# A change to a kernel

A Trainium2 kernel in Tile. Each change is traced through the code before it is run; then its result is given, and at the end why.

## The inputs

From the reference program:

~~~python
D_MODEL = 1024
BATCH = 1
SEQ = 512
DEPTH = 1
DEC_BATCH = 1
DEC_SEQ = 256
PAST_LEN = 128
DA_HEADS = 4
DA_HEAD_DIM = 64
DA_V_DIM = 2 * DA_HEAD_DIM
DA_WIDTH = DA_HEADS * DA_V_DIM
Q_BLOCK = 128
T5_BUCKETS = 32
T5_MAX_DIST = 128
GRID_W = 64
NA_HEADS = 8
NA_HEAD_DIM = 64
NA_WIDTH = NA_HEADS * NA_HEAD_DIM
NA_ROWS_MAX = 8
NA_COLS = 16
SPLIT_SIZES = (
    DA_HEADS * 2 * DA_HEAD_DIM,
    DA_HEADS * 2 * DA_HEAD_DIM,
    DA_WIDTH,
    DA_WIDTH,
    NA_WIDTH,
    NA_WIDTH,
    NA_WIDTH,
    NA_WIDTH,
    2 * D_MODEL,
)
IN_WIDTH = 4 * DA_WIDTH + 4 * NA_WIDTH + 2 * D_MODEL
NORM_EPS = 1e-6
SUBLN_EPS = 1e-5
kernel_name = "gated_diffattn_natten_encoder"
_drawn_inputs = setup_inputs
def setup_inputs(seed: int = 0) -> dict:
    key = jax.random.key(seed)
    ks = jax.random.split(key, 15)
    def nrm(k, shape, scale):
        return jax.random.normal(k, shape, jnp.float32) * scale
    return {
        "x_prompt": nrm(ks[0], (BATCH, SEQ, D_MODEL), 1.0),
        "x_sample": nrm(ks[1], (DEC_BATCH, DEC_SEQ, D_MODEL), 1.0),
        "t5_rel_bias": nrm(ks[2], (T5_BUCKETS, DA_HEADS), 0.5),
        "pre_norm_w": 1.0 + nrm(ks[3], (DEPTH, D_MODEL), 0.05),
        "post_norm_w": 1.0 + nrm(ks[4], (DEPTH, D_MODEL), 0.05),
        "w_in": nrm(ks[5], (DEPTH, D_MODEL, IN_WIDTH), D_MODEL ** -0.5),
        "lambda_q1": nrm(ks[6], (DEPTH, DA_HEAD_DIM), 0.1),
        "lambda_k1": nrm(ks[7], (DEPTH, DA_HEAD_DIM), 0.1),
        "lambda_q2": nrm(ks[8], (DEPTH, DA_HEAD_DIM), 0.1),
        "lambda_k2": nrm(ks[9], (DEPTH, DA_HEAD_DIM), 0.1),
        "subln_w": 1.0 + nrm(ks[10], (DEPTH, DA_V_DIM), 0.05),
        "na_rpb": nrm(ks[11], (DEPTH, NA_HEADS, 2 * NA_ROWS_MAX - 1, 2 * NA_COLS - 1), 0.5),
        "w_o_diff": nrm(ks[12], (DEPTH, DA_WIDTH, D_MODEL), DA_WIDTH ** -0.5),
        "w_o_na": nrm(ks[13], (DEPTH, NA_WIDTH, D_MODEL), NA_WIDTH ** -0.5),
        "w_out": nrm(ks[14], (DEPTH, D_MODEL, D_MODEL), D_MODEL ** -0.5),
    }
def setup_inputs(seed=0):
    import zlib
    import numpy as np
    out = dict(_drawn_inputs(seed))
    spreads = {}
    factors = {'lambda_q1': 3.009, 'lambda_k2': 8.0}
    for name, (base, spread) in spreads.items():
        noise = np.random.default_rng([zlib.crc32(name.encode()), seed]).standard_normal(out[name].shape)
        drawn = base * np.exp(spread * noise) if base else spread * noise
        out[name] = jnp.asarray(drawn.astype(out[name].dtype))
    for name, factor in factors.items():
        out[name] = (out[name] * factor).astype(out[name].dtype)
    return out
~~~

## The kernel

This version passes the check below.

~~~python
from contextlib import ExitStack
import numpy as np
import concourse.bass as bass
import concourse.tile as tile
from concourse import mybir
from concourse.bass_utils import run_bass_kernel_spmd
from concourse.masks import make_identity
F32 = mybir.dt.float32
F32R = mybir.dt.float32r
BF16 = mybir.dt.bfloat16
AF = mybir.ActivationFunctionType
ALU = mybir.AluOpType
P = 128
D = 1024
KT = 8
NP, NS = 512, 256
NT = NP + NS
TT = NT // P
HN = NT // 2
MASKED = -1.0e30
WARM = 9
LAT = dict(st=6.5, tv=2.0, vo=7.0, ss=2.0, s2=4.0, ks=9.0)
def _bucket(rel):
    n = abs(rel)
    b = n if n < 8 else 8 + sum(n >= s for s in (12, 16, 23, 32, 46, 64, 91))
    return b + (16 if rel > 0 else 0)
def _bias_tables(t5, rpb):
    def grid(shape):
        return [a.reshape(-1) for a in np.indices(shape)]
    a = []
    for rows, far in ((8, 48), (4, 32)):
        cq, rq = (x[:, None] for x in grid((P // rows, rows)))
        j, rk = grid((64 + far, rows))
        rel = (rk - rq) * 64 + j - far - cq
        a.append(np.moveaxis(t5[np.vectorize(_bucket)(rel)], -1, 0))
    b = np.full((8, P, 4, 256), MASKED, np.float32)
    def put(kind, own, dr, dc):
        for h in range(8):
            b[h, :, kind][own] = rpb[h][dr[own] + 7, dc[own] + 15]
    def wide(q, k):
        return np.broadcast_arrays(*[x[:, None] for x in q], *[x[None, :] for x in k])
    ci, rq, cj, rk = wide(grid((16, 8)), grid((32, 8)))
    put(0, (cj >= ci) & (cj < ci + 16), rk - rq, cj - ci - 8)
    e, ci, rq, f, cj, rk = wide(grid((2, 8, 8)), grid((2, 16, 8)))
    put(1, e == f, rk - rq, cj + 48 * f - ci - 56 * e)
    for t in range(2):
        ci, rq, cj, rk = wide(grid((32, 4)), grid((64, 4)))
        ci = ci + 32 * t
        start = np.clip(ci - 8, 0, 48)
        put(2 + t, (cj >= start) & (cj < start + 16), rk - rq, cj - ci)
    b = b.reshape(4, 2, P, 4, 256).transpose(0, 2, 3, 1, 4)
    return np.concatenate(a, axis=2), b.reshape(4, P, 2048)
def _ap(t, off, dims):
    return bass.AP(tensor=t.tensor, offset=t.offset + off, ap=[t.ap[0]] + dims)
def encoder(ctx, tc, xT, x_p, x_s, wv, wt, wo, wout, pre_w, post_w, subln, biasA, biasB,
            lams, y_p, y_s):
    nc = tc.nc
    def mm(*a, **k):
        return tc.keep_in_program_order(nc.tensor.matmul(*a, **k))
    def transpose(*a):
        return tc.keep_in_program_order(nc.tensor.transpose(*a))
    def pool(name, stack=ctx, side="left", **kw):
        return stack.enter_context(tc.tile_pool(name=name, side=side, **kw))
    const = pool("const", bufs=1)
    wpool = pool("wpool", bufs=3)
    hT_ctx = ctx.enter_context(ExitStack())
    hpool = pool("hpool", hT_ctx, bufs=1)
    vB_ctx = ctx.enter_context(ExitStack())
    vBpool = pool("vBpool", vB_ctx, bufs=1)
    vA_ctx = ctx.enter_context(ExitStack())
    vApool = pool("vApool", vA_ctx, bufs=1)
    dps = pool("dps", bufs=4, space=bass.MemoryType.PSUM)
    sps = pool("sps", bufs=2, space=bass.MemoryType.PSUM)
    tps = pool("tps", bufs=2, space=bass.MemoryType.PSUM)
    dpool = pool("dram", bufs=1, space=bass.MemoryType.DRAM)
    def dense_tile(nm):
        return dps.tile([P, 512], F32, tag="d", name=nm)
    def sc_tile(nm):
        return sps.tile([P, 512], F32, tag="s", name=nm)
    def tp_tile(nm):
        return tps.tile([P, 512], F32, tag="t", name=nm)
    prew = const.tile([P, KT], F32, name="prew")
    nc.sync.dma_start(prew, pre_w)
    st = ctx.enter_context(ExitStack())
    spool = pool("start", st, side="right", bufs=1)
    warm = spool.tile([P, 512], BF16, name="warm")
    nc.vector.memset(warm, 0.0)
    warm_ps = tp_tile("warm_ps")
    for _ in range(WARM):
        mm(warm_ps, warm[:, 0:P], warm, start=True, stop=True)
    warm_s = const.tile([P, 1], F32, name="warm_s")
    nc.scalar.copy(warm_s, warm[:, 0:1])
    ident = const.tile([P, P], F32, name="ident")
    make_identity(nc, ident)
    mhalf = const.tile([P, TT], F32, name="mhalf")
    nc.vector.memset(mhalf, -0.5)
    def load_raw(src, nm):
        raw = wpool.tile([P, 512], F32, tag="raw", bufs=6, name=nm)
        nc.sync.dma_start(raw, src)
        return raw
    def split(raw, nm, dst=None, bufs=3):
        hi = (dst or wpool).tile([P, 512], F32R, tag="hi", bufs=bufs, name=nm + "h")
        lo = (dst or wpool).tile([P, 512], F32R, tag="lo", bufs=bufs, name=nm + "l")
        split_to(hi, lo, raw)
        return hi, lo
    def load_w(src, nm, dst=None, bufs=3):
        return split(load_raw(src, nm), nm, dst, bufs)
    def split_to(hi, lo, src):
        nc.scalar.copy(hi, src)
        nc.vector.tensor_tensor(lo, src, hi.bitcast(F32), ALU.subtract)
    def tok_rows(xp, xs, j):
        if j < 4:
            return bass.AP(tensor=xp.tensor, offset=xp.offset + 16 * j * D,
                           ap=[[D, 16], [64 * D, 8], [1, D]])
        return bass.AP(tensor=xs.tensor, offset=xs.offset + 32 * (j - 4) * D,
                       ap=[[D, 32], [64 * D, 4], [1, D]])
    xk = [spool.tile([P, NT], F32, name=f"x{k}") for k in range(KT)]
    def sp_dma(*a):
        tc.keep_in_program_order(nc.sync.dma_start(*a))
    def start_loads(k):
        first = slice(0, NT if k else NT // 2)
        sp_dma(xk[k][:, first], xT[:, k, first])
        raws[k] = wpool.tile([P, 512], F32, tag="raw", bufs=6, name=f"wv{k}")
        if k < 2:
            nc.scalar.dma_start(raws[k], wv[k])
        else:
            sp_dma(raws[k], wv[k])
        if k == 0:
            sp_dma(xk[k][:, NT // 2:], xT[:, k, NT // 2:])
        if k >= 2:
            xn.append(spool.tile([P, D], F32, tag="xn", bufs=3, name=f"xn{k}"))
            sp_dma(xn[-1], tok_rows(x_p, x_s, k - 2))
    raws, xn = {}, []
    for k in range(4):
        start_loads(k)
    vA = [vApool.tile([P, 512], F32, name=f"vA{j}") for j in range(TT)]
    vB = [vBpool.tile([P, 512], F32, name=f"vB{j}") for j in range(TT)]
    ssq = spool.tile([P, TT], F32, name="ssq")
    rstd = const.tile([P, TT], F32, name="rstd")
    xp_hl = []
    def h_pair(tag, nm, n=NT):
        return (hpool.tile([P, n], F32R, tag="h" + tag, name="h" + nm),
                hpool.tile([P, n], F32R, tag="l" + tag, name="l" + nm))
    def xprep(k):
        hi, lo = h_pair(f"{k}", f"p{k}")
        xp_hl.append((hi, lo))
        n = NT if k else NT // 2
        for f in [slice(a, a + n) for a in range(0, NT, n)]:
            nc.scalar.activation(hi[:, f], xk[k][:, f], AF.Copy, scale=prew[:, k:k + 1])
            nc.vector.scalar_tensor_tensor(lo[:, f], xk[k][:, f], prew[:, k:k + 1],
                                           hi[:, f].bitcast(F32), ALU.mult, ALU.subtract)
    def v_psum(nm):
        return [dense_tile(f"{nm}d{i}") for i in range(4)] + [sc_tile(f"{nm}s{i}") for i in range(2)]
    def n_mms(out, xh, xl, whi, wlo, first, last, by_part=False):
        terms = ((xh, whi, first, False), (xh, wlo, False, False), (xl, whi, False, last))
        todo = [(j, o, t) for j, o in out for t in range(3)]
        for j, o, t in sorted(todo, key=lambda x: x[2]) if by_part else todo:
            x, w, a, z = terms[t]
            mm(o, x[:, j * P:(j + 1) * P], w, start=a, stop=z)
    def rstd_rows():
        ms = spool.tile([P, TT], F32, name="ms")
        nc.vector.tensor_scalar(ms, ssq, 1.0 / D, 1e-6, ALU.mult, ALU.add)
        nc.gpsimd.tensor_tensor(rstd, ms, mhalf, ALU.pow)
        ones = spool.tile([P, P], F32, name="ones")
        nc.vector.memset(ones, 1.0)
        diag = spool.tile([P, TT, P], F32, tag="ty", bufs=4, name="diag")
        rp = [tp_tile("rp0"), tp_tile("rp1")]
        for j in range(TT):
            nc.vector.tensor_scalar(diag[:, j], ident, rstd[:, j:j + 1], None, ALU.mult)
            mm(rp[j // 4][:, (j % 4) * P:(j % 4 + 1) * P], ones, diag[:, j],
               start=True, stop=True)
        nc.vector.tensor_copy(rb[:, 0:NP], rp[0])
        nc.vector.tensor_copy(rb[:, NP:NT], rp[1][:, 0:NS])
    va_ps = v_psum("va")
    rb = spool.tile([P, NT], F32, name="rb")
    for k in range(KT):
        xprep(k)
        w = split(raws[k], f"wv{k}")
        if k + 4 < KT:
            start_loads(k + 4)
        if k >= 2:
            nc.scalar.activation(xn[k - 2], xn[k - 2], AF.Square, accum_out=ssq[:, k - 2:k - 1])
        if k == 4:
            sub8 = const.tile([P, 1], F32, name="sub8")
            nc.sync.dma_start(sub8, subln)
            lv = spool.tile([P, 4, 64], F32, name="lv")
            nc.sync.dma_start(lv, bass.AP(tensor=lams.tensor, offset=lams.offset,
                                          ap=[[0, P], [64, 4], [1, 64]]))
        outs = list(enumerate(va_ps))
        for o in (outs[:3], outs[3:]) if k == KT - 1 else (outs,):
            n_mms(o, *xp_hl[k], *w, k == 0, k == KT - 1, k == 0)
            if len(o) == 3 and o[0][0] == 0:
                rstd_rows()
    def v_out(dst, ps):
        for j in range(TT):
            if j % 2:
                nc.vector.tensor_scalar(dst[j], ps[j], rstd[:, j:j + 1], None, ALU.mult)
            else:
                nc.scalar.activation(dst[j], ps[j], AF.Copy, scale=rstd[:, j:j + 1])
    v_out(vA, va_ps)
    X, Y, Z = [None] * KT, [None] * 4, [None] * 4
    N1, N2 = slice(0, HN), slice(HN, NT)
    def sub(eng, o, a, b):
        eng.tensor_tensor(o, a, b, ALU.subtract)
    tys = [None] * 4
    def new_split(d, i, nm, src):
        d[i] = h_pair(f"{nm}{i}", f"{nm}{i}_", src.shape[1])
        split_to(*d[i], src)
    def h_diffs(k):
        ha, hb = xk[k], xk[k + 4]
        ty = tys[k] = spool.tile([P, NT], F32, tag="ty", bufs=4, name=f"ty{k}")
        nc.vector.scalar_tensor_tensor(ha, ha, prew[:, k:k + 1], rb, ALU.mult, ALU.mult)
        sub(nc.vector, ty[:, N1], ha[:, N2], ha[:, N1])
        nc.vector.scalar_tensor_tensor(hb, hb, prew[:, k + 4:k + 5], rb, ALU.mult, ALU.mult)
        sub(nc.vector, ty[:, N2], hb[:, N2], ty[:, N1])
        new_split(Y, k, "y", ty)
    def h_first(k):
        X[k] = h_pair(f"{k}", f"{k}_")
        split_to(*[t[:, N1] for t in X[k]], xk[k][:, N1])
    def h_rest():
        for k in range(4):
            new_split(X, k + 4, "", xk[k + 4])
        for k in range(4):
            tz = spool.tile([P, HN], F32, tag="tz", bufs=2, name=f"tz{k}")
            sub(nc.vector, tz, xk[k + 4][:, N2], xk[k][:, N2])
            new_split(Z, k, "z", tz)
        for k in range(4):
            t4 = xk[k][:, N2]
            sub(nc.vector, t4, xk[k + 4][:, N1], tys[k][:, N2])
            split_to(*[t[:, N2] for t in X[k]], t4)
    nc.vector.tensor_scalar(sub8, sub8, 0.8, None, ALU.mult)
    vb_ps = v_psum("vb")
    for n, k in enumerate((0, 4, 1, 5, 2, 6, 3, 7)):
        w = load_w(wv[KT + k], f"wv{KT + k}")
        n_mms(list(enumerate(vb_ps)), *xp_hl[k], *w, n == 0, n == KT - 1)
        if k < 4:
            h_diffs(k)
        else:
            h_first(k - 4)
    v_out(vB, vb_ps)
    h_rest()
    def blocks(X, Y, Z):
        return {
            "B11": lambda k: [t[:, N1] for t in X[k]], "T4": lambda k: [t[:, N2] for t in X[k]],
            "B21": lambda k: [t[:, N1] for t in X[k + 4]],
            "B22": lambda k: [t[:, N2] for t in X[k + 4]],
            "T1": lambda k: [t[:, N1] for t in Y[k]], "T2": lambda k: [t[:, N2] for t in Y[k]],
            "T3": lambda k: Z[k],
        }
    hblk = blocks(X, Y, Z)
    lsum = const.tile([P, 2], F32, name="lsum")
    for i in range(2):
        nc.vector.tensor_tensor(lv[:, 2 * i], lv[:, 2 * i], lv[:, 2 * i + 1], ALU.mult)
        nc.vector.tensor_reduce(lsum[:, i:i + 1], lv[:, 2 * i], mybir.AxisListType.X, ALU.add)
    nc.scalar.activation(lsum, lsum, AF.Exp)
    nlam = const.tile([P, 1], F32, name="nlam")
    nc.vector.tensor_tensor(nlam, lsum[:, 1:2], lsum[:, 0:1], ALU.subtract)
    nc.vector.tensor_scalar(nlam, nlam, 0.2, None, ALU.subtract)
    st.close()
    com = ctx.enter_context(ExitStack())
    cpool = pool("cpool", com, side="right", bufs=2)
    stk = pool("stk", com, side="right", bufs=8)
    ppool = pool("ppool", com, side="right", bufs=5)
    ptpool = pool("ptpool", com, side="right", bufs=2)
    small = pool("small", com, side="right", bufs=4)
    tabpool = pool("tabpool", com, side="right", bufs=2)
    zd = [dpool.tile([P, NT], F32, name=f"zd{k}") for k in range(KT)]
    od = [dpool.tile([P, NT], F32, name=f"od{k}") for k in range(KT)]
    gd = [dpool.tile([P, NT], F32, name=f"gd{k}") for k in range(2 * KT)]
    rows_of = (slice(0, 64), slice(64, P))
    def stack_tiles(nm):
        return tuple(stk.tile([P, NT], F32R, tag="stk", name=nm + a) for a in "hl")
    def make_q(ts, src, n):
        hi, lo = ts[0][:, n], ts[1][:, n]
        nc.scalar.activation(hi, src, AF.Copy, scale=0.125)
        nc.vector.scalar_tensor_tensor(lo, src, 0.125, hi.bitcast(F32), ALU.mult, ALU.subtract)
    def make_k(ts, src, n):
        split_to(ts[0][:, n], ts[1][:, n], src)
    def score_mms(outs, q, k, qsl, ksl):
        for a, b, first, last in ((0, 0, True, False), (0, 1, False, False), (1, 0, False, True)):
            for m, o in enumerate(outs):
                mm(o, qsl(q[a][rows_of[m]]), ksl(k[b][rows_of[m]]), start=first, stop=last)
    def w_blocks(ia, ib, nm):
        a1, a2, b1, b2 = [load_raw(wt[n, :, s * 512:(s + 1) * 512], f"{nm}{n}{s}")
                          for n in (ia, ib) for s in range(2)]
        s1, s2, s4 = [wpool.tile([P, 512], F32, tag="sum", name=f"{nm}s{i}") for i in (1, 2, 4)]
        nc.gpsimd.tensor_tensor(s1, b1, b2, ALU.add)
        nc.gpsimd.tensor_tensor(s2, s1, a1, ALU.subtract)
        nc.gpsimd.tensor_tensor(b1, a1, b1, ALU.subtract)
        nc.gpsimd.tensor_tensor(s4, a2, s2, ALU.subtract)
        return {"A11": a1, "A12": a2, "A22": b2, "S1": s1, "S2": s2, "S3": b1, "S4": s4}
    def product(ps, w, h, first, nm):
        whi, wlo = split(w, nm)
        more = dict(skip_group_check=not first)
        for k in range(4):
            wh, wl = whi[:, k * P:(k + 1) * P], wlo[:, k * P:(k + 1) * P]
            rh, rl = hblk[h](k)
            mm(ps, wh, rh, start=first and k == 0, stop=False, **more)
            mm(ps, wh, rl, start=False, stop=False, **more)
            mm(ps, wl, rh, start=False, stop=k == 3, **more)
            yield 0.49
    held = []
    def pair(ia, ib, nm, use):
        w = w_blocks(ia, ib, nm)
        def bank(i):
            return dense_tile(f"{nm}x{i}")[:, 0:HN]
        def so_far(t, x):
            m = cpool.tile([P, HN], F32, tag=t, name=f"{nm}{t}")
            nc.scalar.copy(m, x)
            return m
        def add(o, x):
            nc.vector.tensor_tensor(o, o, x, ALU.add)
        x1 = bank(1)
        yield from product(x1, w["A11"], "B11", True, nm + "p1")
        m1 = so_far("m1", x1)
        if held:
            yield from held.pop()()
        x3 = bank(3)
        yield from product(x3, w["S1"], "T1", True, nm + "p5")
        m5 = so_far("m5", x3)
        yield from product(x1, w["S2"], "T2", False, nm + "p6")
        u2 = so_far("u2", x1)
        x2 = bank(2)
        yield from product(x2, w["A12"], "B21", True, nm + "p2")
        add(m1, x2)
        use(0, 0, m1)
        yield from product(x1, w["S3"], "T3", False, nm + "p7")
        add(m5, x1)
        use(1, 1, m5)
        yield from product(x3, w["S4"], "B22", False, nm + "p3")
        add(u2, x3)
        use(0, 1, u2)
        def tail():
            yield from product(x1, w["A22"], "T4", False, nm + "p4")
            yield from use(1, 0, x1) or ()
        held.append(tail)
    halves = (N1, N2)
    def qk_pair(kind, i, ia):
        nm = f"{kind}{i}"
        qs, ks = stack_tiles(f"q{nm}"), stack_tiles(f"k{nm}")
        def use(tile_, half, src):
            (make_k if tile_ else make_q)(ks if tile_ else qs, src, halves[half])
            if (tile_, half) == (1, 0):
                val[kind + "q", i], val[kind + "k", i] = qs, ks
                return [(kind + "k", i)]
        yield from pair(ia, ia + 1, nm, use)
    def spill_pair(ia, ib, da, db, nm):
        def use(tile_, half, src):
            if (tile_, half) == (1, 0):
                t = cpool.tile([P, HN], F32, tag="c21", bufs=1, name=f"{nm}c21")
                nc.scalar.copy(t, src)
                src = t
            nc.sync.dma_start((db if tile_ else da)[:, halves[half]], src)
        yield from pair(ia, ib, nm, use)
    def bias_table(kind, n):
        src = (biasA if kind == "A" else biasB)[n]
        t = tabpool.tile([P, 2048], F32, tag="tab", name=f"tab{kind}{n}")
        nc.sync.dma_start(t[:, 0:src.shape[1]], src)
        val["tab" + kind, n] = t
    def a_bias(h, gi, i):
        t = val["tabA", h]
        off, rows, far, cols = ((0, 8, 48, 16), (896, 4, 32, 32))[gi]
        a = off + (far - cols * i) * rows
        return t[:, a:a + 64 * rows].rearrange("p (c r) -> p c r", r=rows)
    def a_group(h, t0, nq, rows, gi):
        nk = nq * P
        x = {}
        key = ("A", h, t0)
        def banks(i):
            nm = f"{h}_{t0}_{i}"
            both = [sc_tile(f"sc{nm}{m}") for m in range(2)]
            for n in range(512 // nk):
                f = slice(n * nk, (n + 1) * nk)
                q0 = t0 + (i + n) * P
                x["sc", i + n] = [sc[:, f] for sc in both]
                score_mms(x["sc", i + n], val["Aq", h], val["Ak", h],
                          lambda t: t[:, q0:q0 + P], lambda t: t[:, t0:t0 + nk])
        def scores(i):
            if nk == 512 or i == 0:
                banks(i)
                for n in range(512 // nk):
                    soft(i + n)
                return (512 // nk) * 3.4 * nk / 2400
            return 0.0
        def soft(i):
            nm = f"{h}_{t0}_{i}"
            b = a_bias(h, gi, i)
            if i == 0:
                x["linv"] = small.tile([P, 4, 2], F32, tag="linv", name=f"linv{h}_{t0}")
                x["ss"] = small.tile([P, 4], F32, tag="ss", name=f"ss{h}_{t0}")
            linv = x["linv"]
            pm = []
            st_ = small.tile([P, 4], F32, tag="st", name=f"st{nm}")
            for m, sc in enumerate(x["sc", i]):
                p = ppool.tile([P, 512], F32, tag="p", name=f"p{nm}{m}")
                nc.vector.tensor_tensor_reduce(
                    out=p[:, 0:nk].rearrange("p (c r) -> p c r", r=rows),
                    in0=sc.rearrange("p (c r) -> p c r", r=rows), in1=b, scale=-1.0,
                    scalar=3.0e38, op0=ALU.add, op1=ALU.min, accum_out=st_[:, m:m + 1])
                nc.scalar.activation(p[:, 0:nk], p[:, 0:nk], AF.Exp, bias=st_[:, m:m + 1],
                                     scale=-1.0, accum_out=st_[:, 2 + m:3 + m])
                pm.append(p)
            nc.vector.reciprocal(linv[:, i], st_[:, 2:4])
            cf = small.tile([P, 1], F32, tag="cf", name=f"cf{nm}")
            nc.vector.tensor_scalar(cf, linv[:, i, 1:2], st_[:, 2:3], nlam, ALU.mult, ALU.mult)
            nc.vector.scalar_tensor_tensor(pm[0][:, 0:nk], pm[1][:, 0:nk], cf, pm[0][:, 0:nk],
                                           ALU.mult, ALU.add)
            x["p", i] = pm[0]
        def turn(i):
            nm = f"{h}_{t0}_{i}"
            pt = tp_tile(f"pt{nm}")
            for k in range(nq):
                transpose(pt[:, k * P:(k + 1) * P], x["p", i][:, k * P:(k + 1) * P], ident)
            pT = ptpool.tile([P, 512], F32, tag="pT", name=f"pT{nm}")
            nc.scalar.copy(pT[:, 0:nk], pt[:, 0:nk])
            x["t", i] = pT
            return nq * 0.109
        def pv(i):
            nm = f"{h}_{t0}_{i}"
            if i == 0:
                x["o"] = (tp_tile if t0 == 0 else sc_tile)(f"o{h}_{t0}")
            o = x["o"][:, i * P:(i + 1) * P]
            for k in range(nq):
                mm(o, x["t", i][:, k * P:(k + 1) * P], vA[t0 // P + k][:, h * P:(h + 1) * P],
                   start=k == 0, stop=k == nq - 1)
            jk = ppool.tile([P, P], F32, tag="jk", bufs=3, name=f"jk{nm}")
            nc.scalar.activation(jk, o, AF.Square, scale=x["linv"][:, i, 0:1],
                                 accum_out=x["ss"][:, i:i + 1])
            if i == nq - 1:
                norm()
            return nq * 0.218
        def norm():
            nm = f"{h}_{t0}"
            fr = small.tile([P, 4], F32, tag="fr", name=f"fr{nm}")
            nc.vector.tensor_scalar(fr[:, 0:nq], x["ss"][:, 0:nq], 1.0 / 128.0, 1e-5,
                                    ALU.mult, ALU.add)
            nc.gpsimd.tensor_tensor(fr[:, 0:nq], fr[:, 0:nq], mhalf[:, 0:nq], ALU.pow)
            nc.vector.tensor_tensor(fr[:, 0:nq], fr[:, 0:nq], x["linv"][:, 0:nq, 0], ALU.mult)
            on = ppool.tile([P, 512], F32, tag="p", name=f"on{nm}")
            for i in range(nq):
                nc.scalar.activation(on[:, i * P:(i + 1) * P], x["o"][:, i * P:(i + 1) * P],
                                     AF.Copy, scale=fr[:, i:i + 1])
            x["on"] = on
        def out():
            nm = f"{h}_{t0}"
            ot = tp_tile(f"ot{nm}")
            for i in range(nq):
                transpose(ot[:, i * P:(i + 1) * P], x["on"][:, i * P:(i + 1) * P], ident)
            uf = ppool.tile([P, 512], F32, tag="p", name=f"uf{nm}")
            nc.scalar.activation(uf[:, 0:nk], ot[:, 0:nk], AF.Copy, scale=sub8)
            nc.sync.dma_start(od[h][:, t0:t0 + nk], uf[:, 0:nk])
            return nq * 0.109
        s = {}
        for i in range(nq):
            deps = [(("Ak", h), LAT["ks"])] + ([(key + ("s", i - 1), LAT["ss"])] if i else [])
            s["s", i] = (key + ("s", i), deps, lambda i=i: scores(i))
            s["t", i] = (key + ("t", i), [(key + ("s", i), LAT["st"])], lambda i=i: turn(i))
            s["v", i] = (key + ("v", i), [(key + ("t", i), LAT["tv"])], lambda i=i: pv(i))
        s["o"] = (key + ("o",), [(key + ("v", nq - 1), LAT["vo"])], out)
        return s
    def a_head(h):
        p, q = a_group(h, 0, 4, 8, 0), a_group(h, NP, 2, 4, 1)
        order = [p["s", 0], p["s", 1], p["s", 2], p["t", 0], p["s", 3], p["v", 0], p["t", 1],
                 q["s", 0], p["v", 1], p["t", 2], q["s", 1], p["v", 2], p["t", 3], p["v", 3],
                 q["t", 0], q["v", 0], q["t", 1], q["v", 1]]
        return order, [p["o"], q["o"]]
    def b_pair(pr):
        x = {}
        key = ("B", pr)
        def shape(i):
            if i < 3:
                return (lambda t: t[:, 64 + i * P:64 + (i + 1) * P],
                        lambda t: t[:, i * P:(i + 2) * P],
                        lambda t: t[:, 64 + i * P:64 + (i + 1) * P], (i, i + 1), 0)
            if i == 3:
                return (lambda t: t, lambda t: _ap(t, 0, [[384, 2], [1, 128]]),
                        lambda t: _ap(t, 0, [[448, 2], [1, 64]]), (0, 3), 1)
            return (lambda t: t[:, NP + (i - 4) * P:NP + (i - 3) * P],
                    lambda t: t[:, NP:NT],
                    lambda t: t[:, (i - 4) * P:(i - 3) * P], (4, 5), i - 2)
        def scores(i):
            both = [sc_tile(f"bs{pr}_{i}{hh}") for hh in range(2)]
            for n in range(2):
                f = slice(n * 256, (n + 1) * 256)
                qs, ks = val["Bq", pr], val["Bk", pr]
                qsl, ksl, _, _, _ = shape(i + n)
                if i + n == 3:
                    qe = []
                    for a in range(2):
                        e = stk.tile([P, P], F32R, tag="qe", bufs=2, name=f"qe{pr}_{a}")
                        nc.vector.tensor_copy(e.rearrange("p (a c) -> p a c", a=2),
                                              _ap(qs[a].bitcast(F32), 0, [[448, 2], [1, 64]]))
                        qe.append(e)
                    qs = qe
                score_mms([sc[:, f] for sc in both], qs, ks, qsl, ksl)
            for n in range(2):
                soft(i + n, [sc[:, n * 256:(n + 1) * 256] for sc in both])
            return 0.82
        def soft(i, sc):
            nm = f"{pr}_{i}"
            bt = shape(i)[4]
            p = ppool.tile([P, 512], F32, tag="p", name=f"bp{nm}")
            st_ = small.tile([P, 4], F32, tag="st", name=f"bst{nm}")
            for hh in range(2):
                f = slice(hh * 256, (hh + 1) * 256)
                nc.vector.tensor_tensor_reduce(
                    out=p[:, f], in0=sc[hh], in1=val["tabB", pr][:, bt * 512 + hh * 256:bt * 512 + (hh + 1) * 256], scale=-1.0, scalar=3.0e38,
                    op0=ALU.add, op1=ALU.min, accum_out=st_[:, hh:hh + 1])
                nc.scalar.activation(p[:, f], p[:, f], AF.Exp, bias=st_[:, hh:hh + 1], scale=-1.0,
                                     accum_out=st_[:, 2 + hh:3 + hh])
            li = small.tile([P, 2], F32, tag="li", name=f"bli{nm}")
            nc.vector.reciprocal(li, st_[:, 2:4])
            for hh in range(2):
                f = slice(hh * 256, (hh + 1) * 256)
                nc.vector.tensor_scalar(p[:, f], p[:, f], li[:, hh:hh + 1], None, ALU.mult)
            x["p", i] = p
        def turn(i):
            nm = f"{pr}_{i}"
            pt = tp_tile(f"bpt{nm}")
            for k in range(4):
                transpose(pt[:, k * P:(k + 1) * P], x["p", i][:, k * P:(k + 1) * P], ident)
            pT = ptpool.tile([P, 512], F32, tag="pT", name=f"bpT{nm}")
            nc.scalar.copy(pT, pt)
            x["t", i] = pT
            return 0.44
        def pv(i):
            nm = f"{pr}_{i}"
            _, _, osl, vts, _ = shape(i)
            if i in (0, 4):
                x["o"] = tp_tile(f"ob{nm}")
            o_p, pT = x["o"], x["t", i]
            for hh in range(2):
                h = 2 * pr + hh
                for k in range(2):
                    mm(osl(o_p[hh * 64:(hh + 1) * 64]), vB[vts[k]][:, h * 64:(h + 1) * 64],
                       pT[:, (2 * hh + k) * P:(2 * hh + k + 1) * P], start=k == 0, stop=k == 1)
            if i in (3, 5):
                t0, n = (0, NP) if i == 3 else (NP, NS)
                uf = ppool.tile([P, 512], F32, tag="p", name=f"buf{nm}")
                nc.scalar.copy(uf[:, 0:n], o_p[:, 0:n])
                nc.sync.dma_start(od[4 + pr][:, t0:t0 + n], uf[:, 0:n])
            return 0.88
        s = {}
        for i in range(6):
            if i % 2 == 0:
                deps = [(("Bk", pr), LAT["ks"])] + ([(key + ("s", i - 2), LAT["s2"])] if i else [])
                s["s", i] = (key + ("s", i), deps, lambda i=i: scores(i))
            s["t", i] = (key + ("t", i), [(key + ("s", i & 6), LAT["st"] + 1.5 * (i & 1))],
                         lambda i=i: turn(i))
            s["v", i] = (key + ("v", i), [(key + ("t", i), LAT["tv"])], lambda i=i: pv(i))
        return [s[a, i] for a, i in (("s", 0), ("s", 2), ("t", 0), ("v", 0), ("t", 1), ("s", 4),
                                     ("v", 1), ("t", 2), ("v", 2), ("t", 3), ("v", 3), ("t", 4),
                                     ("v", 4), ("t", 5), ("v", 5))]
    val, ended = {}, {}
    def weave(dense, steps):
        now, dense_left = 0.0, True
        steps = list(steps)
        while steps or dense_left:
            if steps:
                name, deps, emit = steps[0]
                known = all(d in ended for d, _ in deps)
                ready = max([ended[d] + lat for d, lat in deps], default=0.0) if known else None
                if known and (ready <= now or not dense_left):
                    now = max(now, ready) + emit()
                    ended[name] = now
                    steps.pop(0)
                    continue
            try:
                got = next(dense)
                if isinstance(got, tuple):
                    ended[got] = now
                else:
                    now += got
            except StopIteration:
                dense_left = False
    def dense_work():
        fill = [(2 + 6 * i, 5 + 6 * i, zd[2 * i], zd[2 * i + 1], f"z{i}") for i in range(4)]
        gate = [(24 + 2 * c, 25 + 2 * c, gd[2 * c], gd[2 * c + 1], f"g{c}") for c in range(KT)]
        fill = [fill[0], gate[0], fill[1], gate[1], fill[2], gate[2], fill[3]] + gate[3:]
        per = (2, 1, 1, 1, 1, 1, 1, 1)
        for n in range(8):
            yield from qk_pair("AB"[n // 4], n % 4, 3 * n)
            for _ in range(per[n]):
                yield from spill_pair(*fill.pop(0))
        for f in fill:
            yield from spill_pair(*f)
        yield from held.pop()()
    def bias_step(kind, n):
        def emit():
            bias_table(kind, n)
            return 0.0
        return ((kind, "bias", n), [], emit)
    steps = [bias_step("A", 0)]
    late = []
    for h in range(4):
        ah, outs_ = a_head(h)
        ah.insert(1, bias_step("A", h + 1) if h < 3 else bias_step("B", 0))
        ah[1:1] = late
        late = outs_
        steps += ah
    for pr in range(4):
        bp = b_pair(pr)
        if pr < 3:
            bp.insert(2, bias_step("B", pr + 1))
        bp[2:2] = late
        late = []
        steps += bp
    weave(dense_work(), steps)
    vA_ctx.close()
    vB_ctx.close()
    com.close()
    p4 = ctx.enter_context(ExitStack())
    u = []
    for k in reversed(range(KT)):
        up = pool(f"u{k}", p4, side="right", bufs=1)
        u.insert(0, tuple(up.tile([P, NT], F32R, name=f"u{a}{k}") for a in "hl"))
        if k == 6:
            tzpool = pool("tzpool", p4, side="right", bufs=1)
    gpool = pool("gpool", p4, side="right", bufs=5)
    zpool = pool("zpool", p4, side="right", bufs=2)
    more = ExitStack()
    ztmp = pool("ztmp", more, side="right", bufs=2)
    gates = {}
    def load_gate(c, s):
        g = gpool.tile([P, NT], F32, tag="g", name=f"gt{c}{s}")
        nc.sync.dma_start(g, gd[2 * c + s])
        nc.scalar.activation(g, g, AF.Sigmoid)
        gates[c, s] = g
    cs = (0, 4, 1, 5, 2, 6, 3, 7)
    order = [(c, 0) for c in cs[:3]]
    for n, c in enumerate(cs):
        order += [(c, 1)] + ([(cs[n + 3], 0)] if n + 3 < KT else [])
    for k in range(KT):
        zp = (zpool, ztmp)[k % 2]
        zt = zp.tile([P, NT], F32, tag="zt", name=f"zt{k}")
        ot = zp.tile([P, NT], F32, tag="ot", name=f"ot{k}")
        nc.sync.dma_start(zt, zd[k])
        nc.sync.dma_start(ot, od[k])
        nc.scalar.activation(zt, zt, AF.Silu)
        nc.vector.tensor_tensor(zt, zt, ot, ALU.mult)
        split_to(*u[k], zt)
    for c, s in order[:3]:
        load_gate(c, s)
    more.close()
    hT_ctx.close()
    mpool = pool("mpool", bufs=1)
    xpool = pool("xpool", bufs=1)
    MX, MY, MZ = [None] * KT, [None] * 4, [None] * 4
    part = {}
    def m_pair(nm, n=NT):
        return (mpool.tile([P, n], F32R, name="mh" + nm), mpool.tile([P, n], F32R, name="ml" + nm))
    def m_split(pr, f, src):
        split_to(pr[0][:, f], pr[1][:, f], src)
    def merge_blocks(c, m):
        k = c % 4
        eng = nc.vector if k == 3 else nc.gpsimd
        if c < 4:
            MX[k], MY[k] = m_pair(f"x{k}"), m_pair(f"y{k}")
            ty = zpool.tile([P, NT], F32, tag="ot", name=f"mty{k}")
            m_split(MX[k], N1, m[:, N1])
            sub(eng, ty[:, N1], m[:, N2], m[:, N1])
            m_split(MY[k], N1, ty[:, N1])
            part[k] = m, ty
            return
        ha, ty = part[k]
        MX[c], MZ[k] = m_pair(f"x{c}"), m_pair(f"z{k}", HN)
        sub(eng, ty[:, N2], m[:, N2], ty[:, N1])
        m_split(MY[k], N2, ty[:, N2])
        tz = tzpool.tile([P, HN], F32, tag="tz", bufs=1, name=f"mtz{k}")
        m_split(MX[c], slice(0, NT), m)
        sub(eng, tz, m[:, N2], ha[:, N2])
        sub(eng, ha[:, N2], m[:, N1], ty[:, N2])
        m_split(MZ[k], slice(0, HN), tz)
        m_split(MX[k], N2, ha[:, N2])
    def rb_tile(src, nm, where):
        t = where.tile([P, 512], F32, tag="rb", bufs=4, name=nm)
        nc.sync.dma_start(t, src)
        return t
    def x_right(k, where):
        return [rb_tile(wout[q + k, 1], f"wx{k}{q}", where) for q in (0, 4)]
    def x_sum(k):
        S.append(xpool.tile([P, 512], F32, tag="sum", bufs=4, name=f"xs{k}"))
        nc.gpsimd.tensor_tensor(S[k], *x_right(k, xpool), ALU.add)
    A11, A12, A21, A22, S = [], [], [], [], []
    late = []
    for c, s in order:
        if (c, s) not in gates:
            load_gate(c, s)
        g = gates[c, s]
        whi, wlo = load_w(wo[c, :, s * 512:(s + 1) * 512], f"wo{c}{s}")
        bank = (dense_tile, sc_tile, dense_tile)[order.index((c, s)) % 3]
        ps = [bank(f"y{c}{s}{i}")[:, 0:HN] for i in range(2)]
        for k in range(4):
            wh, wl = whi[:, k * P:(k + 1) * P], wlo[:, k * P:(k + 1) * P]
            uh, ul = u[4 * s + k]
            for w_, r_, a, z in ((wh, uh, k == 0, False), (wh, ul, False, False),
                                 (wl, uh, False, k == 3)):
                for i in range(2):
                    mm(ps[i], w_, r_[:, halves[i]], start=a, stop=z)
        n = order.index((c, s))
        if 6 <= n < 10:
            x_sum(n - 6)
        if n in (11, 12):
            for t, a in zip(x_right(n - 11, xpool), (A21, A22)):
                a.append(t)
        for i in range(2):
            nc.vector.tensor_tensor(g[:, halves[i]], g[:, halves[i]], ps[i], ALU.mult)
        if late:
            merge_blocks(*late.pop())
        if s:
            mf = zpool.tile([P, NT], F32, tag="zt", name=f"mf{c}")
            nc.vector.tensor_tensor(mf, gates[c, 0], gates[c, 1], ALU.add)
            late.append((c, mf))
        if (c, s) == (cs[-2], 1):
            merge_blocks(*late.pop())
            A11 += [load_raw(wout[k, 0], f"wx{k}a") for k in range(4)]
    mblk = blocks(MX, MY, MZ)
    xr = [None] * TT
    def x_mms(x, blk, k, i, w, first, f=slice(0, 512)):
        sh, sl = [a[:, i * P:(i + 1) * P] for a in mblk[blk](k)]
        more = dict(skip_group_check=not first)
        mm(x[:, f], sh, w[0][:, f], start=first and k == 0, stop=False, **more)
        mm(x[:, f], sh, w[1][:, f], start=False, stop=False, **more)
        mm(x[:, f], sl, w[0][:, f], start=False, stop=k == 3, **more)
    def x_product(xs, w, nm, blk, first):
        for k in range(4):
            wk = split(w[k], f"{nm}{k}")
            for i in range(3):
                x_mms(xs[i], blk, k, i, wk, first)
    def pin(x, on=True):
        return tc.keep_in_program_order(x) if on else x
    def root(j):
        r = rs[:, j:j + 1]
        pin(nc.vector.tensor_reduce(r, sq[:, j], mybir.AxisListType.X, ALU.add))
        pin(nc.gpsimd.tensor_tensor(r, r, mhalf[:, 0:1], ALU.pow))
    def finish(j):
        rows = tok_rows(y_p, y_s, j)
        for s, y in enumerate(yt[j]):
            pin(nc.vector.scalar_tensor_tensor(y, y, rs[:, j:j + 1], xr[j][:, s * 512:s * 512 + 512],
                                               ALU.mult, ALU.add))
            (nc.scalar if s and j == 2 else nc.sync).dma_start(
                bass.AP(tensor=rows.tensor, offset=rows.offset + s * 512,
                        ap=list(rows.ap[:2]) + [[1, 512]]), y)
    def add(o, x, pinned=False):
        pin(nc.vector.tensor_tensor(o, o, x, ALU.add), pinned)
    def use(b, t, i, src, eng=None, pinned=False, f=slice(0, 512), part=0):
        j = i + 3 * t
        jk = fpool.tile([P, 512], F32, tag="jk", bufs=2, name=f"jk{b}{j}{part}")
        pin(nc.scalar.activation(jk[:, f], src, AF.Square, scale=1.0 / 32.0,
                                 accum_out=sq[:, j, b + part:b + part + 1]), pinned)
        pin((eng or nc.vector).tensor_tensor(yt[j][b][:, f], src,
                                             postb[:, b * 512 + f.start:b * 512 + f.stop],
                                             ALU.mult), pinned)
    x1 = [tp_tile("o1t0"), tp_tile("o1t1"), sc_tile("o1s")]
    x3 = [sc_tile("o3s"), dense_tile("o3d0"), dense_tile("o3d1")]
    x_product(x1, A11, "x1", "B11", True)
    merge_blocks(*late.pop())
    p4.close()
    fpool = pool("fpool", side="right", bufs=1)
    kpool = pool("kpool", side="right", bufs=1)
    xrpool = pool("xrpool", side="right", bufs=1)
    for k in (2, 3):
        for t, a in zip(x_right(k, fpool), (A21, A22)):
            a.append(t)
    A12 += [load_raw(wout[4 + k, 0], f"wx{k}c") for k in range(4)]
    postb = kpool.tile([P, D], F32, name="postb")
    nc.sync.dma_start(postb, bass.AP(tensor=post_w.tensor, offset=post_w.offset,
                                     ap=[[0, P], [1, D]]))
    sq = kpool.tile([P, TT, 4], F32, name="sq")
    nc.vector.memset(sq, 0.0)
    nc.vector.memset(sq[:, :, 3:4], 1e-6)
    rs = kpool.tile([P, TT], F32, name="rs")
    m1, m5, u2, y4 = [[kpool.tile([P, 512], F32, name=f"{nm}_{i}") for i in range(3)]
                      for nm in ("m1", "m5", "u2", "y4")]
    yt = [(m1[j], y4[j]) if j < 3 else (u2[j - 3], m5[j - 3]) for j in range(TT)]
    def so_far(m, xs):
        for i in range(3):
            nc.scalar.copy(m[i], xs[i])
    so_far(m1, x1)
    x_product(x3, S, "x5", "T1", True)
    so_far(m5, x3)
    for k in range(4):
        nc.gpsimd.tensor_tensor(S[k], S[k], A11[k], ALU.subtract)
    x_product(x1, S, "x6", "T2", False)
    so_far(u2, x1)
    for k in range(4):
        nc.gpsimd.tensor_tensor(S[k], A12[k], S[k], ALU.subtract)
    x_product(x3, S, "x3", "B22", False)
    for k in range(4):
        nc.gpsimd.tensor_tensor(A21[k], A11[k], A21[k], ALU.subtract)
    for i in range(3):
        add(u2[i], x3[i])
        use(0, 1, i, u2[i])
    x2 = [dense_tile(f"o2d{i}") for i in range(3)]
    x_product(x2, A12, "x2", "B21", True)
    for j in (3, 4, 5, 0, 1, 2):
        xr[j] = xrpool.tile([P, D], F32, tag="xr", bufs=6, name=f"xr{j}")
        nc.sync.dma_start(xr[j], tok_rows(x_p, x_s, j))
    for i in range(3):
        add(m1[i], x2[i])
        use(0, 0, i, m1[i])
    def split_in(k, src, nm, *where):
        t = [w[0].tile([P, 512], F32R, tag=w[1], bufs=w[2], name=f"{nm}{k}{a}")
             for w, a in zip(where, "hl")]
        split_to(*t, src[k])
        return t
    raw = wpool, "raw", 6
    w7 = [split_in(k, A21, "x7", raw, raw) if k < 3 else split(A21[k], f"x7{k}") for k in range(4)]
    w4 = [split_in(k, A22, "x4", (kpool, "x4h", 4), (xpool, "sum", 4)) for k in range(4)]
    for i in range(3):
        for k in range(4):
            x_mms(x1[i], "T3", k, i, w7[k], False)
        add(m5[i], x1[i], True)
        use(1, 1, i, m5[i], pinned=True)
        root(3 + i)
        if i:
            finish(2 + i)
    for i in range(3):
        fs = (slice(0, 256), slice(256, 512)) if i == 2 else (slice(0, 512),)
        for f in fs:
            for k in range(4):
                x_mms(x1[i], "T4", k, i, w4[k], False, f)
        for n, f in enumerate(fs):
            use(1, 0, i, x1[i][:, f], None, True, f, n)
        root(i)
        if i < 2:
            finish((5, 0)[i])
        else:
            finish(1)
            finish(2)
def _layout(i):
    x_p = np.ascontiguousarray(i["x_prompt"][0])
    x_s = np.ascontiguousarray(i["x_sample"][0])
    xp = x_p.reshape(8, 64, D).transpose(1, 0, 2).reshape(NP, D)
    xs = x_s.reshape(4, 64, D).transpose(1, 0, 2).reshape(NS, D)
    xT = np.concatenate([xp, xs]).T.reshape(KT, P, NT).transpose(1, 0, 2)
    w = i["w_in"][0]
    def cols(a, n):
        return w[:, a:a + n].reshape(KT, P, n).transpose(1, 0, 2)
    def rows(m):
        return m.reshape(KT, P, 512)
    order = []
    for h in range(4):
        order += [h * P, 512 + h * P, 1536 + h * P]
    for h in range(4):
        order += [2048 + h * P, 2560 + h * P, 3584 + h * P]
    for c in range(8):
        order += [4096 + c * P, 5120 + c * P]
    wt = np.stack([cols(a, P).reshape(P, 1024) for a in order])
    wv = np.concatenate([rows(w[:, a:a + 512]) for a in (1024, 3072)])
    wo = np.concatenate([i["w_o_diff"][0], i["w_o_na"][0]])
    wo = wo.reshape(KT, P, KT, P).transpose(2, 1, 0, 3).reshape(KT, P, 1024)
    wx = i["w_out"][0]
    wout = wx.reshape(KT, P, 2, 512).transpose(0, 2, 1, 3)
    bias_a, bias_b = _bias_tables(i["t5_rel_bias"], i["na_rpb"][0])
    lams = np.stack([i[n][0] for n in ("lambda_q1", "lambda_k1", "lambda_q2", "lambda_k2")])
    return {
        "xT": xT, "x_p": x_p, "x_s": x_s, "wv": wv, "wt": wt, "wo": wo, "wout": wout,
        "pre_w": i["pre_norm_w"][0].reshape(KT, P).T, "post_w": i["post_norm_w"][0],
        "subln": i["subln_w"][0].reshape(P, 1), "biasA": bias_a, "biasB": bias_b, "lams": lams,
    }
def kernel(**inputs):
    import concourse.bacc as bacc
    arrays = {k: np.ascontiguousarray(v) for k, v in
              _layout({k: np.asarray(v) for k, v in inputs.items()}).items()}
    nc = bacc.Bacc("TRN2", target_bir_lowering=False, num_devices=1)
    args = [nc.dram_tensor(n, a.shape, mybir.dt.from_np(a.dtype), kind="ExternalInput").ap()
            for n, a in arrays.items()]
    outs = [nc.dram_tensor(n, s, F32, kind="ExternalOutput").ap()
            for n, s in (("y_p", (NP, D)), ("y_s", (NS, D)))]
    with tile.TileContext(nc) as tc, ExitStack() as ctx:
        encoder(ctx, tc, *args, *outs)
    r = run_bass_kernel_spmd(nc, [arrays], core_ids=[0])
    res = r.results[0]
    return res["y_p"].reshape(1, NP, D), res["y_s"].reshape(1, NS, D)
~~~

## The check

Each version is built for the chip and then run in the instruction-level simulator with its race detector on. The run must end, and the outputs must be finite and agree with the reference within bounds. A version can fail by a data race, a semaphore race, a deadlock, NaN or inf, wrong values, a read of memory that it has not written, or a refusal by the build. The simulator fills memory that was never written with NaN and refuses most reads of bytes that still belong to an earlier tile. Tile gives a tile its slot at its first write; tiles of one tag take their slots in the order in which the code first writes them, while other ready work may be reordered; a deadlock over slots is found when the kernel is built.

## Change 1, to the kernel above

~~~diff
--- before.py
+++ after.py
@@ -217,13 +217,15 @@
     def h_first(k):
         X[k] = h_pair(f"{k}", f"{k}_")
         split_to(*[t[:, N1] for t in X[k]], xk[k][:, N1])
-    def h_rest():
+    def h_lower():
         for k in range(4):
             new_split(X, k + 4, "", xk[k + 4])
+    def h_across():
         for k in range(4):
             tz = spool.tile([P, HN], F32, tag="tz", bufs=2, name=f"tz{k}")
             sub(nc.vector, tz, xk[k + 4][:, N2], xk[k][:, N2])
             new_split(Z, k, "z", tz)
+    def h_last():
         for k in range(4):
             t4 = xk[k][:, N2]
             sub(nc.vector, t4, xk[k + 4][:, N1], tys[k][:, N2])
@@ -238,7 +240,6 @@
         else:
             h_first(k - 4)
     v_out(vB, vb_ps)
-    h_rest()
     def blocks(X, Y, Z):
         return {
             "B11": lambda k: [t[:, N1] for t in X[k]], "T4": lambda k: [t[:, N2] for t in X[k]],
@@ -256,14 +257,6 @@
     nlam = const.tile([P, 1], F32, name="nlam")
     nc.vector.tensor_tensor(nlam, lsum[:, 1:2], lsum[:, 0:1], ALU.subtract)
     nc.vector.tensor_scalar(nlam, nlam, 0.2, None, ALU.subtract)
-    st.close()
-    com = ctx.enter_context(ExitStack())
-    cpool = pool("cpool", com, side="right", bufs=2)
-    stk = pool("stk", com, side="right", bufs=8)
-    ppool = pool("ppool", com, side="right", bufs=5)
-    ptpool = pool("ptpool", com, side="right", bufs=2)
-    small = pool("small", com, side="right", bufs=4)
-    tabpool = pool("tabpool", com, side="right", bufs=2)
     zd = [dpool.tile([P, NT], F32, name=f"zd{k}") for k in range(KT)]
     od = [dpool.tile([P, NT], F32, name=f"od{k}") for k in range(KT)]
     gd = [dpool.tile([P, NT], F32, name=f"gd{k}") for k in range(2 * KT)]
@@ -337,8 +330,11 @@
     halves = (N1, N2)
     def qk_pair(kind, i, ia):
         nm = f"{kind}{i}"
-        qs, ks = stack_tiles(f"q{nm}"), stack_tiles(f"k{nm}")
+        made = []
         def use(tile_, half, src):
+            if not made:
+                made.extend(stack_tiles(f"{a}{nm}") for a in "qk")
+            qs, ks = made
             (make_k if tile_ else make_q)(ks if tile_ else qs, src, halves[half])
             if (tile_, half) == (1, 0):
                 val[kind + "q", i], val[kind + "k", i] = qs, ks
@@ -605,7 +601,21 @@
         bp[2:2] = late
         late = []
         steps += bp
-    weave(dense_work(), steps)
+    dense = dense_work()
+    for _ in range(4):
+        next(dense)
+    h_lower()
+    h_across()
+    h_last()
+    st.close()
+    com = ctx.enter_context(ExitStack())
+    cpool = pool("cpool", com, side="right", bufs=2)
+    stk = pool("stk", com, side="right", bufs=8)
+    ppool = pool("ppool", com, side="right", bufs=5)
+    ptpool = pool("ptpool", com, side="right", bufs=2)
+    small = pool("small", com, side="right", bufs=4)
+    tabpool = pool("tabpool", com, side="right", bufs=2)
+    weave(dense, steps)
     vA_ctx.close()
     vB_ctx.close()
     com.close()
@@ -780,14 +790,14 @@
     x_product(x3, S, "x5", "T1", True)
     so_far(m5, x3)
     for k in range(4):
-        nc.gpsimd.tensor_tensor(S[k], S[k], A11[k], ALU.subtract)
+        pin(nc.gpsimd.tensor_tensor(S[k], S[k], A11[k], ALU.subtract))
     x_product(x1, S, "x6", "T2", False)
     so_far(u2, x1)
     for k in range(4):
-        nc.gpsimd.tensor_tensor(S[k], A12[k], S[k], ALU.subtract)
+        pin(nc.gpsimd.tensor_tensor(S[k], A12[k], S[k], ALU.subtract))
     x_product(x3, S, "x3", "B22", False)
     for k in range(4):
-        nc.gpsimd.tensor_tensor(A21[k], A11[k], A21[k], ALU.subtract)
+        pin(nc.gpsimd.tensor_tensor(A21[k], A11[k], A21[k], ALU.subtract))
     for i in range(3):
         add(u2[i], x3[i])
         use(0, 1, i, u2[i])
~~~

### Trace

1. The diff, hunk by hunk.
   - `h_rest` becomes `h_lower`, `h_across` and `h_last`: tiles `X`, `Z` in `hpool`, `tz` in `spool`.
   - The `h_rest()` call after `v_out(vB, vb_ps)` goes.
   - `st.close()` and the six right-side pools move down.
   - `qk_pair` takes its `stk` tiles (8 slots) at the first `use`.
   - `dense_work()` is advanced by four `next` calls, then the three parts run, `spool` closes, the pools open, `weave` follows.
   - Three loops of GpSimd subtractions on `S`, `A12`, `A11`, `A21` gain `pin`; tags "sum" in `xpool`, "raw" in `wpool`, "rb".

2. How far do four `next` calls go? The first enters `qk_pair("A", 0, 0)`, then `pair`, `w_blocks` and `x1 = bank(1)`, then `product(x1, w["A11"], "B11", ...)`, which has `yield 0.49` at the end of each trip k = 0..3. The fourth call stops at the yield of k = 3. `so_far("m1", x1)`, the first line using `cpool`, runs only on the fifth, inside `weave`, after `cpool` is bound. `made.extend(...)` runs later still, so `stk` is bound too. No name is read early.

3. Does p1 read bytes already written? "B11" is `X[k][:, N1]` for k = 0..3. `h_first(k - 4)` ran for k = 4, 5, 6, 7 in the vb loop and filled `X[0]`..`X[3]` on N1. `h_last` later writes only N2 of those tiles. "T2", "B21", "T3" and "T4" come after p1, hence after the three parts. Closed by `h_first(k - 4)`.

4. Do the three parts keep their mutual order? `h_across` reads `xk[k][:, N2]` before `h_last` overwrites it in place through `t4`; the calls stand in that order. All are traced before `st.close()`. Closed.

5. Space with `spool` open during p1: `hpool` holds 48 + 24 + 12 = 84 KiB, `wpool` 12 + 6 + 6 + 6 = 30, `vA` and `vB` 24, `const` under 1. `spool` holds xk 24, xn 12, ty 12, rb 3, tz 3, warm 1, lv 1, ones 0.5, about 57. The sum is about 196 KiB against the 208 KiB the Trainium skill gives as usable. It fits, more than 5 KiB clear.

6. PSUM and weave: `x1` takes a "d" slot after vb's four, whose readers are in `v_out(vB, vb_ps)`, as before. The lost 4 × 0.49 shifts `now` for every later event equally; the first step has no dependencies and costs 0. The lazy `stk` tiles are still first written q then k, because `use(0, 0, m1)` precedes `use(1, 1, m5)`. `made` holds two tuples, unpacked as `qs, ks`. Closed.

7. Now the pins. `pin` is defined above these lines and calls `tc.keep_in_program_order`, the same helper that orders matmuls and `root`'s GpSimd pow. Its body is not printed; its name and those uses say that these twelve pinned instructions, with no other GpSimd instruction between them in the code, keep code order. The new GpSimd order is:
   - `S[k] = S[k] - A11[k]`, k = 0..3;
   - `S[k] = A12[k] - S[k]`, k = 0..3;
   - `A21[k] = A11[k] - A21[k]`, k = 0..3.

   Are operands legal? All are SBUF float32 tiles and the instructions are unchanged. Closed for legality.

8. Do the slots permit that order? `A11 += [load_raw(wout[k, 0], ...)]` takes four "raw" tiles. `A12 += [load_raw(wout[4 + k, 0], ...)]` takes four more. `load_raw` uses `tag="raw", bufs=6`. Eight tiles over six slots: after A11[0..3] and A12[0], A12[1], all six are taken. A12[2] gets a slot only when one of those is released, after its last reader.

9. Which of the six can be released first? A11[k] is read by the x1 split, by `S[k] - A11[k]` and last by `A21[k] = A11[k] - A21[k]`. So A11[0] frees only after the first trip of the third GpSimd loop. A12[0] is read by `A12[0] - S[0]` and last by the split in `x_product(x2, A12, "x2", "B21", True)`.

10. Could the A12[0] split run early and free a slot? Its `hi` and `lo` tiles share tags "hi" and "lo" with the x3 product's splits of `S[0..3]`, which stand before it in the code. Tiles of one tag are first written in code order, so x2's first `hi` follows x3's `hi` for S[2] and S[3]. The x3 split of S[2] reads `A12[2] - S[2]`, which needs A12[2]. That path is shut until A12[2] is loaded.

11. What did the version before do? The A21[0] subtraction was free to move: its inputs are A11[0], needed after its earlier reads, and the `A21` tile loaded through "rb". It could run ahead of `S[2] = A12[2] - S[2]`, free A11[0] and give A12[2] its slot. That freedom is what `pin` removes.

12. With the pins, trip by trip. First loop: S[0..3] proceed, as A11 is loaded and the x5 splits have read S. Second loop: k = 0 and k = 1 proceed with A12[0], A12[1]. At k = 2 the subtraction needs the DMA into A12[2]. That DMA needs a "raw" slot; the earliest is A11[0]'s, after the third loop's k = 0, which the pins place behind the second loop's k = 2 and k = 3. The cycle is: S[2] subtraction → A12[2] load → release of A11[0] → A21[0] subtraction → S[2] subtraction.

13. Does another tile of "raw" loosen this? The `wo` loads through `load_w` come earlier and are released by their own splits, so at best all six slots are free for A11 and A12; six is the ceiling. The later raw tiles in `split_in` come after A12 and only add demand. `A21` and `A22` use "rb" slots in `xpool` and `fpool`, not "raw". Nothing breaks the cycle.

14. Weighing: the first half of the change, with the generator advanced and the pools opened later, closes at each place. The pinned GpSimd loops form a cycle over the six "raw" slots. It does not depend on timing, since the count 4 + 4 > 6 and the code order are fixed. The slot allocator meets it while the kernel is built, before any value is computed. The one open matter is the unprinted body of `keep_in_program_order`, whose existing uses agree with the reading taken. The forecast is a deadlock.

Verdict before the run: it deadlocks (chance of passing: 5 in 100).

### Result

The version deadlocked.

~~~text
DeadlockException: Deadlock detected!
Tile wx2c_6320 (needed by I-6321, InstDMACopy from kernel.py::99) is waiting for a slot of tag 'raw' of pool 'wpool' (bufs=6); all of that tag's slots are held by wx0a_6167, wx0c_6316, wx1a_6169, wx1c_6318, wx2a_6171, wx3a_6173.
Tile x42l_6635 (needed by I-6637, InstTensorTensor from kernel.py::110) is waiting for a slot of tag 'sum' of pool 'xpool' (bufs=4); all of that tag's slots are held by x40l_6627, x41l_6631, xs2_5853, xs3_5906.
If the tiles on a line above must be live at the same time, raise bufs= for their tag or give some of them another tag.
  line 881, in kernel: with tile.TileContext(nc) as tc, ExitStack() as ctx:
~~~

## Trying a fix

Steps 8 to 12 found this: wx2c is A12[2], and the six "raw" holders are A11[0..3] with A12[0] and A12[1]. The "sum" line for x42l, behind xs2 and xs3, follows from it. The pinned A21 loop must precede the pinned A12 loop.

~~~diff
--- before.py
+++ after.py
@@ -795,8 +795,8 @@
     so_far(u2, x1)
     for k in range(4):
+        pin(nc.gpsimd.tensor_tensor(A21[k], A11[k], A21[k], ALU.subtract))
+    for k in range(4):
         pin(nc.gpsimd.tensor_tensor(S[k], A12[k], S[k], ALU.subtract))
     x_product(x3, S, "x3", "B22", False)
-    for k in range(4):
-        pin(nc.gpsimd.tensor_tensor(A21[k], A11[k], A21[k], ALU.subtract))
     for i in range(3):
         add(u2[i], x3[i])
~~~

The A21 subtractions need only A11 and the "rb" tiles, so all four A11 slots free before S[2] needs A12[2]. All twelve pins stay. Values are unchanged, since S is not touched and A21 is read only by the later x7 splits. No tile is added. The remaining risk is a fault in the moved pools or the advanced generator that the deadlock hid; the trace closes those places, so passing is likely. Chance of passing: 91 in 100.

The patched version passed the check.

The run confirms that the new loop order ends the deadlock, and the advanced generator and late pools passed with it; the patched version was not run on a chip. The patch cures the fault. "must precede" is too strong: `A21[0]` ahead of `S[2]` and `A21[1]` ahead of `S[3]` suffice for the slots. Given up is any start of the `A12` subtractions before all four of `A21`.

## Why change 1 failed

A pinned instruction may not wait for a tile whose slot is freed only by an instruction pinned behind it. The rule comes from the message and the code's slot counts, and the run of the patched version bears it out. Before the change the third loop carried no pin, so its subtractions could release `A11` tiles first.

On a chip. The build stops while the instructions are being ordered, so no program exists and nothing reaches a chip.

On a chip. The build stops while the instructions are being ordered, so no program exists and nothing reaches a chip.

The trace in hindsight. The forecast was right. Steps 8, 9 and 12 decided it, and they hold. One step is false in a detail: step 13 says that the `wo` loads come earlier, but `A11` is loaded at the end of the trip `(cs[-2], 1)`, which is (3, 1), and the `wo` load of the last trip, (7, 1), is written after it. That load still stands before the `A12` loads and its "raw" slot is released by its own split, so the ceiling of six and the cycle stand. Step 7 rested on the unprinted body of `keep_in_program_order`; the deadlock, and the pass once only the order of pinned loops changed, support its reading. The message's wait on "sum" was not listed in the trace; it follows from the same stall. The patched version keeps the advanced generator and the late pools, so its pass supports steps 2 to 6 as far as the check goes.

To carry over. When instructions are pinned to code order, count the slots of each tag they read and check that no pinned instruction waits for a tile whose slot is freed only by a later pinned one.
